# A change to a kernel

A Trainium2 kernel in Tile. Each change is traced through the code before it is run; then its result is given, and at the end why.

## The inputs

From the reference program:

~~~python
D_MODEL = 1024
BATCH = 1
SEQ = 256
DEPTH = 2
N_MIXERS = 2
BLOCK_Q = 128
DA_HEADS = 8
DA_HEAD_DIM = 64
SB_HEADS = 16
SB_HEAD_DIM = 64
REL_BUCKETS = 32
REL_MAX_DIST = 128
MOE_GROUPS = 4
MOE_EXPERTS_PER_GROUP = 8
MOE_TOP_K = 2
MOE_HIDDEN = 512
N_EXPERTS = MOE_GROUPS * MOE_EXPERTS_PER_GROUP
DEEPNORM_ALPHA = (2 * DEPTH) ** 0.25
DEEPNORM_BETA = (8 * DEPTH) ** -0.25
LN_EPS = 1e-5
RMS_EPS = 1e-6
NEG_INF = -1e30
N_DA_LAYERS = (DEPTH + 1) // 2
N_SB_LAYERS = DEPTH // 2
kernel_name = "hybrid_diffattn_stickbreak_hmoe_deepnorm"
~~~

The reference program's inputs, by name, type and shape:

~~~text
x: float32 [1, 256, 1024]
rel_table: float32 [32, 8]
da_wq: float32 [1, 1024, 1024]
da_wk: float32 [1, 1024, 1024]
da_wv: float32 [1, 1024, 1024]
da_wo: float32 [1, 1024, 1024]
da_lq1: float32 [1, 64]
da_lk1: float32 [1, 64]
da_lq2: float32 [1, 64]
da_lk2: float32 [1, 64]
da_subln_g: float32 [1, 128]
sb_wq: float32 [1, 1024, 1024]
sb_wk: float32 [1, 1024, 1024]
sb_wv: float32 [1, 1024, 1024]
sb_wo: float32 [1, 1024, 1024]
ln_mix_g: float32 [2, 1024]
ln_mix_b: float32 [2, 1024]
ln_ffn_g: float32 [2, 1024]
ln_ffn_b: float32 [2, 1024]
moe_w_group: float32 [2, 1024, 4]
moe_b_group: float32 [2, 4]
moe_w_expert: float32 [2, 1024, 32]
moe_b_expert: float32 [2, 32]
moe_w1: float32 [2, 32, 1024, 512]
moe_w3: float32 [2, 32, 1024, 512]
moe_w2: float32 [2, 32, 512, 1024]
~~~

## The kernel

This version passes the check below.

~~~python
import math
from contextlib import ExitStack
import concourse.bass as bass
import concourse.tile as tile
from concourse import mybir
from concourse._compat import with_exitstack
F32 = mybir.dt.float32
F32R = mybir.dt.float32r
BF = mybir.dt.bfloat16
I32 = mybir.dt.int32
AF = mybir.ActivationFunctionType
OP = mybir.AluOpType
AX = mybir.AxisListType
ET = mybir.EngineType
P = 128
D = 1024
S = 256
NT = S // P
KC = D // P
DEPTH = 2
N_EXP = 32
N_GRP = 4
EPG = 8
HID = 512
BUCKETS = 32
MAX_DIST = 128
ALPHA = (2 * DEPTH) ** 0.25
LAM_INIT = 0.8 - 0.6 * math.exp(0.0)
NEG = -1e30
CAP = 64
GRP = 256 // CAP
VEC = 384
RING = 12
@with_exitstack
def trunk(ctx: ExitStack, tc: tile.TileContext, a, out, dbg=None):
    nc = tc.nc
    ctx.enter_context(tc.manual_schedule())
    cp = ctx.enter_context(tc.tile_pool(name="cp", bufs=1))
    pS = ctx.enter_context(tc.tile_pool(name="pS", bufs=2, space=bass.MemoryType.PSUM))
    pA = ctx.enter_context(tc.tile_pool(name="pA", bufs=2, space=bass.MemoryType.PSUM))
    pY = ctx.enter_context(tc.tile_pool(name="pY", bufs=2, space=bass.MemoryType.PSUM))
    dr = ctx.enter_context(tc.tile_pool(name="dr", bufs=1, space=bass.MemoryType.DRAM))
    rg = ctx.enter_context(tc.tile_pool(name="rg", bufs=RING))
    def bankS():
        return pS.tile([P, 2, 512], F32, name="bS")
    def bankA():
        return pA.tile([P, 512], F32, name="bA")
    def bankY():
        return pY.tile([P, 512], F32, name="bY")
    stream = []
    def add_cols(w, h, i):
        v = w.rearrange("(k p) n -> p k n", p=P)
        stream.append((v[:, 4 * i:4 * i + 4, h * 512:(h + 1) * 512], 4, 512))
    for layer in range(DEPTH):
        pre = "da" if layer == 0 else "sb"
        for nm, h in (("_wq", 0), ("_wk", 0), ("_wq", 1), ("_wk", 1), ("_wv", 0), ("_wv", 1)):
            for i in range(2):
                add_cols(a[pre + nm][0], h, i)
        for i in range(2):
            for h in range(2):
                add_cols(a[pre + "_wo"][0], h, i)
        for e in range(N_EXP):
            v1 = a["moe_w1"][layer, e].rearrange("(k p) n -> p k n", p=P)
            v3 = a["moe_w3"][layer, e].rearrange("(k p) n -> p k n", p=P)
            v2 = a["moe_w2"][layer, e].rearrange("(c p) n -> p c n", p=P)
            for i in range(2):
                stream.append((v1[:, 4 * i:4 * i + 4], 4, 512))
                stream.append((v3[:, 4 * i:4 * i + 4], 4, 512))
            for i in range(2):
                stream.append((v2[:, 2 * i:2 * i + 2], 2, 1024))
    ring = {}
    state = {"issued": 0, "used": 0}
    def issue():
        n = state["issued"]
        if n == len(stream):
            return
        src, g, w = stream[n]
        t = rg.tile([P, 2048], F32, name="w").rearrange("p (g w) -> p g w", g=g)
        nc.sync.dma_start(t, src)
        ring[n] = t
        state["issued"] = n + 1
    def take(n):
        n0 = state["used"]
        state["used"] = n0 + n
        return [ring.pop(n0 + i) for i in range(n)]
    def refill(n):
        for _ in range(n):
            issue()
    tab = cp.tile([BUCKETS, 8], F32, name="tab")
    nc.sync.dma_start(tab, a["rel_table"])
    oneh0 = ctx.enter_context(tc.tile_pool(name="oneh", bufs=1))
    oneh = oneh0.tile([BUCKETS, VEC], F32, name="oneh")
    nc.sync.dma_start(oneh, a["c_bucket"])
    x = cp.tile([P, NT, D], F32, name="x")
    xv = a["x"][0].rearrange("(t p) d -> p t d", p=P)
    for t in range(NT):
        nc.sync.dma_start(x[:, t, :], xv[:, t, :])
    refill(4)
    jp = cp.tile([P, P], F32, name="jp")
    nc.gpsimd.iota(jp, pattern=[[1, P]], base=0, channel_multiplier=-1, allow_small_or_imprecise_dtypes=True)
    ident = cp.tile([P, P], F32, name="ident")
    nc.vector.tensor_scalar(ident, jp, 0.0, None, op0=OP.is_equal)
    identb = cp.tile([P, P], BF, name="identb")
    nc.vector.tensor_scalar(identb, jp, 0.0, None, op0=OP.is_equal)
    upb = cp.tile([P, P], BF, name="upb")
    nc.vector.tensor_scalar(upb, jp, 0.0, None, op0=OP.is_gt)
    oneb = cp.tile([P, P], BF, name="oneb")
    nc.vector.memset(oneb, 1.0)
    negu = cp.tile([P, P], F32, name="negu")
    nc.vector.tensor_scalar(negu, jp, 0.0, -1.0, op0=OP.is_le, op1=OP.mult)
    negone = cp.tile([P, P], F32, name="negone")
    nc.vector.memset(negone, -1.0)
    maskb = cp.tile([P, P], BF, name="maskb")
    nc.vector.tensor_scalar(maskb, jp, 0.0, NEG, op0=OP.is_le, op1=OP.mult)
    scaled = cp.tile([P, P], F32, name="scaled")
    nc.vector.tensor_scalar(scaled, ident, ALPHA, None, op0=OP.mult)
    io = cp.tile([P, 256], F32, name="io")
    nc.gpsimd.iota(io, pattern=[[1, 256]], base=1, channel_multiplier=0, allow_small_or_imprecise_dtypes=True)
    wt8 = cp.tile([P, 8], F32, name="wt8")
    nc.gpsimd.iota(wt8, pattern=[[-1, 8]], base=8, channel_multiplier=0, allow_small_or_imprecise_dtypes=True)
    flip = cp.tile([P, P], F32, name="flip")
    nc.gpsimd.iota(flip, pattern=[[1, P]], base=-(P - 1), channel_multiplier=1, allow_small_or_imprecise_dtypes=True)
    nc.vector.tensor_scalar(flip, flip, 0.0, None, op0=OP.is_equal)
    mhalf = cp.tile([P, 16], F32, name="mhalf")
    nc.vector.memset(mhalf, -0.5)
    wr = cp.tile([P, KC, 36], F32, name="wr")
    rb = cp.tile([P, 36], F32, name="rb")
    def row(ap, n):
        return bass.AP(tensor=ap.tensor, offset=ap.offset, ap=[[0, P], [1, n]])
    def load_layer(layer):
        nc.sync.dma_start(wr[:, :, 0:4], a["moe_w_group"][layer].rearrange("(k p) n -> p k n", p=P))
        nc.sync.dma_start(wr[:, :, 4:36], a["moe_w_expert"][layer].rearrange("(k p) n -> p k n", p=P))
        nc.sync.dma_start(rb[:, 0:4], row(a["moe_b_group"][layer], 4))
        nc.sync.dma_start(rb[:, 4:36], row(a["moe_b_expert"][layer], 32))
    def ln_stats(st, t, h, src):
        nc.vector.bn_stats(st[t][:, h, :], src)
    def ln_tiles():
        return [sm.tile([P, 2, 6], F32, name=f"st{t}") for t in range(NT)]
    def ln_scale(st, t):
        mv = sm.tile([P, 2], F32, name="mv")
        rs = sm.tile([P, 1], F32, name="rs")
        nc.vector.bn_aggr(mv, st[t])
        nc.vector.tensor_scalar(rs, mv[:, 1:2], 1e-5, None, op0=OP.add)
        nc.gpsimd.tensor_tensor(rs, rs, mhalf[:, 0:1], op=OP.pow)
        return mv, rs
    def ln_apply(t, src, mv, rs, gt):
        for h in range(2):
            c = slice(h * 512, (h + 1) * 512)
            nc.vector.scalar_tensor_tensor(x[:, t, c], src[h], mv[:, 0:1], gt[0][:, c], op0=OP.subtract, op1=OP.mult)
        z = x[:, t, :]
        nc.vector.scalar_tensor_tensor(z, z, rs, gt[1], op0=OP.mult, op1=OP.add)
    def halves(t):
        return [x[:, t, 0:512], x[:, t, 512:D]]
    sm = ctx.enter_context(tc.tile_pool(name="sm", bufs=2))
    def transpose_x(put):
        for t in range(NT):
            for k in range(0, KC, 4):
                ps = bankA()
                for kk in range(4):
                    nc.tensor.transpose(ps[:, kk * P:(kk + 1) * P], x[:, t, (k + kk) * P:(k + kk + 1) * P], ident)
                put(t, k, ps.rearrange("p (k n) -> p k n", k=4))
    def attention(layer, ph):
        def split(dh, dl, src, pool=False):
            (nc.vector.tensor_copy if pool else nc.scalar.copy)(dh, src)
            (nc.gpsimd if pool else nc.vector).tensor_tensor(dl, src, dh.bitcast(F32), op=OP.subtract)
        xh = ph.tile([P, KC, S], F32R, name="xh")
        xl = ph.tile([P, KC, S], F32R, name="xl")
        nc.scalar.preload_act_table_set("natural_log_exp_and_others")
        transpose_x(lambda t, k, ps: split(xh[:, k:k + 4, t * P:(t + 1) * P], xl[:, k:k + 4, t * P:(t + 1) * P], ps))
        oh, ol = {}, {}
        hold = {}
        def put_o(c, ps, scale=None):
            i = c // 4
            if c % 4 == 0:
                oh[i] = ph.tile([P, 4, S], F32R, name=("oh", "xh")[i])
                ol[i] = ph.tile([P, 4, S], F32R, name=("ol", "xl")[i])
            dh, dl = oh[i][:, c % 4, :], ol[i][:, c % 4, :]
            if scale is None:
                split(dh, dl, ps)
            else:
                nc.scalar.activation(dh, ps, AF.Copy, scale=scale)
                nc.vector.scalar_tensor_tensor(dl, ps, scale, dh.bitcast(F32), op0=OP.mult, op1=OP.subtract)
        npiece = [0]
        def piece():
            n = npiece[0]
            if n == 32:
                return None
            npiece[0] = n + 1
            if n % 2 == 0:
                hold["w"], = take(1)
            j = n % 2
            src = hold["w"][:, 2 * j:2 * j + 2, :]
            wh = ph.tile([P, 2, 512], F32R, name="wh", bufs=3)
            wl = ph.tile([P, 2, 512], F32R, name="wl", bufs=3)
            split(wh, wl, src, pool=n % 2 == 1)
            if j:
                refill(1)
            return wh, wl
        def proj_T(ps, k0, wh, wl):
            for cb in range(4):
                o = ps[cb // 2][:, (cb % 2) * 256:(cb % 2) * 256 + 256]
                cs = slice(cb * P, (cb + 1) * P)
                for kk in range(2):
                    k = k0 + kk
                    nc.tensor.matmul(o, wh[:, kk, cs], xh[:, k, :], start=k == 0 and cb % 2 == 0, stop=False,
                                     skip_group_check=True)
                    nc.tensor.matmul(o, wh[:, kk, cs], xl[:, k, :], start=False, stop=False, skip_group_check=True)
                    nc.tensor.matmul(o, wl[:, kk, cs], xh[:, k, :], start=False, stop=k == KC - 1,
                                     skip_group_check=True)
        def proj_N(ps, sh, sl, k0, c0, wh, wl):
            for t in range(NT):
                ts = slice(t * P, (t + 1) * P)
                for kk in range(2):
                    k = k0 + kk
                    c = c0 + kk
                    nc.tensor.matmul(ps[t], sh[:, c, ts], wh[:, kk, :], start=k == 0, stop=False)
                    nc.tensor.matmul(ps[t], sh[:, c, ts], wl[:, kk, :], start=False, stop=False)
                    nc.tensor.matmul(ps[t], sl[:, c, ts], wh[:, kk, :], start=False, stop=k == KC - 1)
        run = (diff_heads if layer == 0 else stick_heads)(ph, put_o)
        side = run.plan
        ahead = [piece(), piece()]
        acc = {}
        for u in range(32):
            ahead.append(piece())
            cur = ahead.pop(0)
            if u < 24:
                kind, q = divmod(u, 4)
                if q == 0:
                    ps = [bankA(), bankA()]
                if kind < 4:
                    proj_T(ps, 2 * q, *cur)
                else:
                    proj_N(ps, xh, xl, 2 * q, 2 * q, *cur)
                if q == 3:
                    if kind < 4:
                        d = ph.tile([P, 4, S], F32, name="qk"[kind % 2] + "T", bufs=2 - kind % 2)
                        for b in range(2):
                            sv = ps[b].rearrange("p (k n) -> p k n", k=2)
                            if kind % 2 == 0:
                                nc.scalar.mul(d[:, 2 * b:2 * b + 2, :], sv, 0.125)
                            else:
                                nc.vector.tensor_copy(d[:, 2 * b:2 * b + 2, :], sv)
                        (run.q, run.k)[kind % 2].append(d)
                    else:
                        v = ph.tile([P, NT, 512], F32, name="v")
                        nc.vector.tensor_copy(v[:, 0, :], ps[0])
                        nc.scalar.copy(v[:, 1, :], ps[1])
                        run.v.append(v)
            else:
                i, r = divmod(u - 24, 4)
                h, q = divmod(r, 2)
                if i == 0 and q == 0:
                    if h == 0:
                        acc[h] = [bankA(), bankA()]
                    else:
                        b2 = bankS()
                        acc[h] = [b2[:, 0], b2[:, 1]]
                proj_N(acc[h], oh[i], ol[i], 4 * i + 2 * q, 2 * q, *cur)
            if u == 24:
                gt = []
                for nm in ("ln_mix_g", "ln_mix_b"):
                    g = ph.tile([P, D], F32, name="qT", bufs=2)
                    nc.scalar.dma_start(g, row(a[nm][layer], D))
                    gt.append(g)
            for f, *args in side.get(u, []):
                f(*args)
            if u in (29, 31):
                h = (u - 29) // 2
                if h == 0:
                    st = ln_tiles()
                    sc = []
                for t in range(NT):
                    z = halves(t)[h]
                    nc.vector.scalar_tensor_tensor(z, z, ALPHA, acc[h][t], op0=OP.mult, op1=OP.add)
                    ln_stats(st, t, h, z)
                    if h:
                        sc.append(ln_scale(st, t))
                if h:
                    for t in range(NT):
                        ln_apply(t, halves(t), *sc[t], gt)
    class Heads:
        def __init__(self):
            self.q, self.k, self.v = [], [], []
    def diff_heads(ph, put_o):
        R = Heads()
        lq = ph.tile([P, 4, 64], F32, name="lq")
        for i, nm in enumerate(("da_lq1", "da_lk1", "da_lq2", "da_lk2")):
            nc.sync.dma_start(lq[:, i, :], row(a[nm], 64))
        sg = ph.tile([P, 1], F32, name="sg")
        nc.sync.dma_start(sg, a["da_subln_g"].rearrange("o p -> p o"))
        ps = bankY()
        nc.tensor.matmul(ps[0:8, 0:VEC], tab, oneh, start=True, stop=True)
        vec = ph.tile([8, VEC], F32, name="vec")
        nc.vector.tensor_copy(vec, ps[0:8, 0:VEC])
        nc.vector.memset(vec[:, S:], NEG)
        scr = dr.tile([8, VEC], F32, name="scr")
        nc.sync.dma_start(scr, vec)
        btr = []
        for i in range(2):
            br = ph.tile([P, 4, S], F32, name=("oh", "ol")[i])
            nc.sync.dma_start(br, bass.AP(tensor=scr.tensor, offset=scr.offset + 4 * i * VEC,
                                          ap=[[1, P], [VEC, 4], [1, S]]))
            btr.append(br)
        refill(RING - 4)
        load_layer(0)
        nlam = ph.tile([P, 1], F32, name="nlam")
        def prepare():
            pr = ph.tile([P, 2, 64], F32, name="pr")
            nc.vector.tensor_tensor(pr, lq[:, 0:4:2, :], lq[:, 1:4:2, :], op=OP.mult)
            ls = ph.tile([P, 2], F32, name="ls")
            nc.vector.reduce_sum(ls, pr, axis=AX.X)
            nc.scalar.activation(ls, ls, AF.Exp)
            nc.vector.tensor_tensor(nlam, ls[:, 1:2], ls[:, 0:1], op=OP.subtract)
            nc.vector.tensor_scalar(nlam, nlam, -LAM_INIT, None, op0=OP.add)
            nc.vector.tensor_scalar(sg, sg, 1.0 - LAM_INIT, None, op0=OP.mult)
        def bias(i):
            if i % 2 == 0:
                R.bt = ph.tile([P, 4, S], F32, name="bt")
            ps = bankY()
            nc.tensor.matmul(ps, flip, btr[i // 2][:, 2 * (i % 2):2 * (i % 2) + 2, :].rearrange("p h n -> p (h n)"),
                             start=True, stop=True)
            nc.scalar.copy(R.bt[:, 2 * (i % 2):2 * (i % 2) + 2, :], ps.rearrange("p (h n) -> p h n", h=2))
        cols = (slice(0, 128), slice(128, 384))
        bcol = (slice(128, 256), slice(0, 256))
        held = {}
        def s1(h):
            sc = bankS()
            qT, kT = R.q[h // 4], R.k[h // 4]
            for t in range(NT):
                for c in range(2):
                    pr_ = slice(c * 64, c * 64 + 64)
                    nc.tensor.matmul(sc[:, c, cols[t]], qT[pr_, h % 4, t * P:(t + 1) * P],
                                     kT[pr_, h % 4, 0:(t + 1) * P], start=True, stop=True)
            p = ph.tile([P, 2, VEC], F32, name="f3", bufs=2)
            mx = sm.tile([P, 2, NT], F32, name="mx")
            ss = sm.tile([P, 2, NT], F32, name="ss")
            for c in range(2):
                for t in range(NT):
                    nc.vector.tensor_tensor_reduce(p[:, c, cols[t]], sc[:, c, cols[t]], R.bt[:, h % 4, bcol[t]],
                                                   1.0, NEG, OP.add, OP.max, mx[:, c, t:t + 1])
            nc.vector.tensor_scalar(mx, mx, -1.0, None, op0=OP.mult)
            for c in range(2):
                for t in range(NT):
                    nc.scalar.activation(p[:, c, cols[t]], p[:, c, cols[t]], AF.Exp, bias=mx[:, c, t:t + 1],
                                         accum_out=ss[:, c, t:t + 1])
            held[h] = p, ss
        def s2(h):
            p, ss = held.pop(h)
            ri = sm.tile([P, 2, NT], F32, name="ri", bufs=6)
            cf = sm.tile([P, NT], F32, name="cf")
            nc.vector.reciprocal(ri, ss)
            nc.vector.scalar_tensor_tensor(cf, ss[:, 0, :], nlam, ri[:, 1, :], op0=OP.mult, op1=OP.mult)
            at = ph.tile([P, VEC], F32, name="at", bufs=3)
            for t in range(NT):
                nc.vector.scalar_tensor_tensor(at[:, cols[t]], p[:, 1, cols[t]], cf[:, t:t + 1], p[:, 0, cols[t]],
                                               op0=OP.mult, op1=OP.add)
            held[h] = at, ri
        def s3(h):
            at, ri = held.pop(h)
            ps = bankY()
            for b in range(3):
                nc.tensor.transpose(ps[:, b * P:(b + 1) * P], at[:, b * P:(b + 1) * P], ident)
            aT = ph.tile([P, VEC], F32, name="aT", bufs=5)
            nc.scalar.copy(aT, ps[:, 0:VEC])
            held[h] = aT, ri
        def s4(h):
            aT, ri = held.pop(h)
            v = R.v[h // 4]
            if h % 4 == 0:
                R.o = ph.tile([P, NT, 512], F32, name="o")
            po = bankY()
            hs = slice((h % 4) * P, (h % 4 + 1) * P)
            nc.tensor.matmul(po[:, 0:P], aT[:, 0:P], v[:, 0, hs], start=True, stop=True)
            nc.tensor.matmul(po[:, P:2 * P], aT[:, P:2 * P], v[:, 0, hs], start=True, stop=False)
            nc.tensor.matmul(po[:, P:2 * P], aT[:, 2 * P:3 * P], v[:, 1, hs], start=False, stop=True)
            nc.vector.tensor_tensor(R.o[:, :, hs], po[:, 0:256].rearrange("p (t n) -> p t n", t=NT),
                                    ri[:, 0, :, None].to_broadcast([P, NT, P]), op=OP.mult)
        def norm(t):
            ov = R.o[:, t, :].rearrange("p (h n) -> p h n", h=4)
            sq = ph.tile([P, 4, P], F32, name="f3", bufs=2)
            ms = sm.tile([P, 4], F32, name="ms")
            nc.scalar.activation(sq, ov, AF.Square)
            nc.vector.reduce_sum(ms, sq, axis=AX.X)
            nc.vector.tensor_scalar(ms, ms, 1.0 / P, 1e-6, op0=OP.mult, op1=OP.add)
            nc.gpsimd.tensor_tensor(ms, ms, mhalf[:, 0:4], op=OP.pow)
            nc.vector.tensor_tensor(ov, ov, ms[:, :, None].to_broadcast([P, 4, P]), op=OP.mult)
        def turn(h):
            ps = bankY()
            for t in range(NT):
                nc.tensor.transpose(ps[:, t * P:(t + 1) * P], R.o[:, t, (h % 4) * P:(h % 4 + 1) * P], ident)
            put_o(h, ps[:, 0:256], sg)
        R.plan = {u: [] for u in range(32)}
        for u, f, *args in (
                (4, prepare), (5, bias, 0), (6, bias, 1), (15, bias, 2), (15, bias, 3),
                (8, s1, 0), (9, s1, 1), (10, s2, 0), (11, s1, 2), (11, s2, 1), (11, s3, 0), (12, s3, 1), (13, s1, 3),
                (13, s2, 2), (14, s3, 2), (15, s2, 3), (16, s1, 4), (16, s3, 3), (17, s1, 5), (18, s2, 4), (19, s1, 6),
                (19, s2, 5), (20, s4, 0), (20, s4, 1), (20, s4, 2), (20, s4, 3), (20, s1, 7), (20, s3, 4), (21, s2, 6),
                (21, norm, 0), (21, s3, 5), (22, s2, 7), (22, norm, 1), (22, s3, 6), (23, turn, 0), (23, turn, 1),
                (23, turn, 2), (23, turn, 3), (23, s3, 7), (24, s4, 4), (24, s4, 5), (24, s4, 6), (24, s4, 7),
                (25, norm, 0), (25, norm, 1), (27, turn, 4), (27, turn, 5), (27, turn, 6), (27, turn, 7)):
            R.plan[u].append((f,) + tuple(args))
        return R
    def stick_heads(ph, put_o):
        R = Heads()
        held = {}
        def l1(c):
            zs = bankS()
            qT, kT = R.q[c // 4], R.k[c // 4]
            for b in range(2):
                for j in range(2):
                    hr = slice(j * 64, j * 64 + 64)
                    o = zs[:, j, 0:256] if b == 0 else zs[:, j, 256:384]
                    nc.tensor.matmul(o, kT[hr, c % 4, b * P:(b + 1) * P], qT[hr, c % 4, b * P:S], start=b == 0,
                                     stop=False, skip_group_check=True)
            for j in range(2):
                nc.tensor.matmul(zs[:, j, 0:P], identb, maskb, start=False, stop=False, skip_group_check=True)
                nc.tensor.matmul(zs[:, j, 256:384], identb, maskb, start=False, stop=False, skip_group_check=True)
            l = ph.tile([P, 2, VEC], F32, name="l", bufs=2)
            nc.scalar.activation(l, zs[:, :, 0:VEC], AF.Abs)
            nc.scalar.activation(l, l, AF.Exp, scale=-1.0)
            nc.scalar.activation(l, l, AF.Ln, bias=1.0)
            held[c] = zs, l
        def l2(c):
            zs, l = held[c]
            nc.vector.scalar_tensor_tensor(l, zs[:, :, 0:VEC], 0.0, l, op0=OP.max, op1=OP.add)
        def l3(c):
            zs, sps = held.pop(c)
            for j in range(2):
                z, sp = zs[:, j], sps[:, j]
                nc.tensor.matmul(z[:, 0:256], negu, sp[:, 0:256], start=False, stop=False, skip_group_check=True)
                nc.tensor.matmul(z[:, 256:384], negu, sp[:, 256:384], start=False, stop=False, skip_group_check=True)
                nc.tensor.matmul(z[:, P:256], negone, sp[:, 256:384], start=False, stop=True, skip_group_check=True)
            w = ph.tile([P, 2, VEC], F32, name="wt", bufs=5)
            nc.scalar.activation(w, zs[:, :, 0:VEC], AF.Exp)
            held[c] = w
        def l4(c):
            ws = held.pop(c)
            v = R.v[c // 4]
            ps = bankY()
            for b in range(2):
                for j in range(2):
                    hc = slice((c % 4) * P + j * 64, (c % 4) * P + j * 64 + 64)
                    o = ps[j * 64:(j + 1) * 64, b * P:256]
                    nc.tensor.matmul(o, v[:, b, hc], ws[:, j, 0:256] if b == 0 else ws[:, j, 256:384],
                                     start=b == 0, stop=b == 1, skip_group_check=True)
            put_o(c, ps[:, 0:256])
        R.plan = {u: [] for u in range(32)}
        for c in range(8):
            R.plan[8 + 2 * c].append((l1, c))
            R.plan[10 + 2 * c] += [(l2, c), (l3, c)]
        for u, c in ((20, 0), (20, 1), (21, 2), (21, 3), (24, 4), (24, 5), (25, 6), (26, 7)):
            R.plan[u].append((l4, c))
        return R
    def moe(layer, ph):
        xT = ph.tile([P, KC, S], F32, name="xg", bufs=2)
        transpose_x(lambda t, k, ps: (nc.scalar.copy if k else nc.vector.tensor_copy)(
            xT[:, k:k + 4, t * P:(t + 1) * P], ps))
        xh = ph.tile([P, NT, D], F32R, name="xh")
        xl = ph.tile([P, NT, D], F32R, name="xl")
        for t in range(NT):
            nc.scalar.copy(xh[:, t, :], x[:, t, :])
            nc.gpsimd.tensor_tensor(xl[:, t, :], x[:, t, :], xh[:, t, :].bitcast(F32), op=OP.subtract)
        ps = bankY()
        for t in range(NT):
            for k in range(KC):
                nc.tensor.matmul(ps[:, t * 36:(t + 1) * 36], xT[:, k, t * P:(t + 1) * P], wr[:, k, :],
                                 start=k == 0, stop=k == KC - 1)
        lg = ph.tile([P, NT, 36], F32, name="lg")
        nc.vector.tensor_tensor(lg, ps[:, 0:72].rearrange("p (t n) -> p t n", t=NT),
                                rb[:, None, :].to_broadcast([P, NT, 36]), op=OP.add)
        def sml(n, nm, dt=F32):
            return ph.tile([P, NT, n], dt, name=nm)
        def first_max(src, n, nm):
            m = sml(1, nm + "m")
            nc.vector.reduce_max(m, src, axis=AX.X)
            h = sml(n, nm + "h")
            nc.vector.tensor_tensor(h, src, m.to_broadcast([P, NT, n]), op=OP.is_equal)
            nc.vector.tensor_tensor(h, h, wt8[:, None, 8 - n:].to_broadcast([P, NT, n]), op=OP.mult)
            m2 = sml(1, nm + "n")
            nc.vector.reduce_max(m2, h, axis=AX.X)
            nc.vector.tensor_tensor(h, h, m2.to_broadcast([P, NT, n]), op=OP.is_equal)
            return m, h
        gm, gh = first_max(lg[:, :, 0:4], 4, "g")
        tmp = ph.tile([P, NT, N_GRP, EPG], F32, name="tmp")
        ghb = gh[:, :, :, None].to_broadcast([P, NT, N_GRP, EPG])
        nc.vector.tensor_tensor(tmp, lg[:, :, 4:36].rearrange("p t (g e) -> p t g e", g=N_GRP), ghb, op=OP.mult)
        sel = sml(EPG, "sel")
        nc.vector.reduce_sum(sel, tmp.rearrange("p t g e -> p t e g"), axis=AX.X)
        m1, h1 = first_max(sel, 8, "a")
        nc.vector.scalar_tensor_tensor(sel, h1, NEG, sel, op0=OP.mult, op1=OP.add)
        m2, h2 = first_max(sel, 8, "b")
        m8 = sml(8, "m8")
        nc.vector.tensor_tensor(m8, h1, h2, op=OP.add)
        mk = ph.tile([P, NT, N_GRP, EPG], BF, name="mk")
        nc.vector.tensor_tensor(mk, ghb, m8[:, :, None, :].to_broadcast([P, NT, N_GRP, EPG]), op=OP.mult)
        mk = mk.rearrange("p t g e -> p t (g e)")
        ps = bankY()
        nc.tensor.matmul(ps[:, 0:32], upb, mk[:, 0, :], start=True, stop=True)
        nc.tensor.matmul(ps[:, 32:64], oneb, mk[:, 0, :], start=True, stop=False)
        nc.tensor.matmul(ps[:, 32:64], upb, mk[:, 1, :], start=False, stop=True)
        nc.tensor.matmul(ps[:, 64:96], oneb, mk[:, 0, :], start=True, stop=False)
        nc.tensor.matmul(ps[:, 64:96], oneb, mk[:, 1, :], start=False, stop=True)
        pos = sml(N_EXP, "pos")
        nc.vector.scalar_tensor_tensor(pos, ps[:, 0:64].rearrange("p (t e) -> p t e", t=NT), 1.0, mk,
                                       op0=OP.add, op1=OP.mult)
        cnt = ph.tile([1, N_EXP], I32, name="cnt")
        gate = ph.tile([P, NT, N_GRP, EPG], F32, name="gate")
        def finish_gates():
            nc.vector.tensor_copy(cnt, ps[0:1, 64:96])
            ge = sml(4, "ge")
            nc.vector.tensor_tensor(ge, lg[:, :, 0:4], gm.to_broadcast([P, NT, 4]), op=OP.subtract)
            ex = sml(1, "ex")
            nc.vector.tensor_tensor(ex, m2, m1, op=OP.subtract)
            nc.scalar.activation(ge, ge, AF.Exp)
            nc.scalar.activation(ex, ex, AF.Exp)
            nc.scalar.preload_act_table_set("silu_and_others")
            gs = sml(1, "gs")
            nc.vector.reduce_sum(gs, ge, axis=AX.X)
            den = sml(1, "den")
            nc.vector.scalar_tensor_tensor(den, ex, 1.0, gs, op0=OP.add, op1=OP.mult)
            w1 = sml(1, "w1")
            nc.vector.reciprocal(w1, den)
            w2 = sml(1, "w2")
            nc.vector.tensor_tensor(w2, ex, w1, op=OP.mult)
            g8 = sml(8, "g8")
            g8b = sml(8, "g8b")
            nc.vector.tensor_tensor(g8, h1, w1.to_broadcast([P, NT, 8]), op=OP.mult)
            nc.vector.tensor_tensor(g8b, h2, w2.to_broadcast([P, NT, 8]), op=OP.mult)
            nc.vector.tensor_tensor(g8, g8, g8b, op=OP.add)
            nc.vector.tensor_tensor(gate, ghb, g8[:, :, None, :].to_broadcast([P, NT, N_GRP, EPG]), op=OP.mult)
        acc = []
        for t in range(NT):
            b2 = bankS()
            acc.append([b2[:, 0], b2[:, 1]])
        def gather(g):
            oh = ph.tile([P, NT, GRP, CAP], F32R, name="oh", bufs=2)
            for t in range(NT):
                nc.vector.tensor_tensor(oh[:, t], io[:, None, 0:CAP].to_broadcast([P, GRP, CAP]),
                                        pos[:, t, g * GRP:(g + 1) * GRP, None].to_broadcast([P, GRP, CAP]),
                                        op=OP.is_equal)
            xg = ph.tile([P, KC, GRP * CAP], F32, name="xg", bufs=2)
            for k in range(0, KC, 2):
                ps = bankA()
                for kk in range(2):
                    c = slice((k + kk) * P, (k + kk + 1) * P)
                    n = 0
                    for t in range(NT):
                        for part in (xh, xl):
                            nc.tensor.matmul(ps[:, kk * 256:kk * 256 + 256], part[:, t, c],
                                             oh[:, t].rearrange("p e c -> p (e c)"), start=n == 0, stop=n == 3)
                            n += 1
                (nc.scalar.copy if k % 4 else nc.vector.tensor_copy)(
                    xg[:, k:k + 2, :], ps.rearrange("p (k n) -> p k n", k=2))
            return xg
        def combine(gT, yh, yl, last=False):
            for t in range(NT):
                for h in range(2):
                    c = slice(h * 512, (h + 1) * 512)
                    nc.tensor.matmul(acc[t][h], gT[:, t * P:(t + 1) * P], yh[:, c], start=False, stop=False,
                                     skip_group_check=True)
                    nc.tensor.matmul(acc[t][h], gT[:, t * P:(t + 1) * P], yl[:, c], start=False, stop=last,
                                     skip_group_check=True)
        def gates(e, ids, tag):
            rep = list(ids.shape[1:])
            gg = ph.tile([P, NT] + rep, F32, name="gg" + tag, bufs=1 if tag else 2)
            for t in range(NT):
                nc.vector.tensor_scalar(gg[:, t], ids, pos[:, t, e:e + 1], None, op0=OP.is_equal)
            ps = bankA()
            for t in range(NT):
                g = gg[:, t] if len(rep) == 1 else gg[:, t].rearrange("p a b -> p (a b)")
                nc.tensor.transpose(ps[:, t * P:(t + 1) * P], g, ident)
            for t in range(NT):
                g = gg[:, t] if len(rep) == 1 else gg[:, t].rearrange("p a b -> p (a b)")
                nc.tensor.matmul(ps[:, S:S + 1], g, gate[:, t, e:e + 1], start=t == 0, stop=t == NT - 1)
            gT = ph.tile([P, S], F32R, name="gT" + tag, bufs=1 if tag else 2)
            nc.scalar.copy(gT, ps[:, 0:S])
            gs = ph.tile([P, 1], F32, name="gv" + tag, bufs=1 if tag else 2)
            nc.vector.tensor_copy(gs, ps[:, S:S + 1])
            return gT, gs
        def narrow(e, xs, ids, C, w1, w3, w2, fill, tag, between=None):
            nt = P // C
            W = 2 * HID // nt
            nch = W // P
            ps = bankA()
            for k in range(KC):
                for j in range(nt):
                    w = (w1, w3)[2 * j // nt][k // 4]
                    j2 = j % (nt // 2)
                    nc.tensor.matmul(ps[j * C:(j + 1) * C, 0:W], xs(k), w[:, k % 4, j2 * W:(j2 + 1) * W],
                                     start=k == 0, stop=k == KC - 1, skip_group_check=True, tile_position=(0, j * C))
            u = ph.tile([P, W], F32, name="u" + tag)
            nc.vector.tensor_copy(u[:, 0:256], ps[:, 0:256])
            if W > 256:
                nc.scalar.copy(u[:, 256:W], ps[:, 256:W])
            gT, gs = gates(e, ids[:, None, :].to_broadcast([P, nt, C]), tag)
            if between is not None:
                between()
            ps = bankA()
            for c in range(nch):
                nc.tensor.transpose(ps[:, c * P:(c + 1) * P], u[:, c * P:(c + 1) * P], ident)
            pv = ps[:, 0:W].rearrange("p (c n) -> p c n", c=nch)
            fill()
            s = ph.tile([P, nch, 64], F32, name="s" + tag)
            nc.scalar.activation(s, pv[:, :, 0:64], AF.Silu)
            hT = ph.tile([P, nt // 2, nch, C], F32, name="hT" + tag)
            for h in range(nt // 2):
                nc.vector.tensor_tensor(hT[:, h], s[:, :, h * C:(h + 1) * C], pv[:, :, 64 + h * C:64 + (h + 1) * C],
                                        op=OP.mult)
            hT = hT.rearrange("p h c n -> p (h c) n")
            yt = "m" if tag else ""
            yh = ph.tile([P, D], F32R, name="yh" + yt)
            yl = ph.tile([P, D], F32R, name="yl" + yt)
            per = 4 // nt
            for h in range(2):
                ps = bankY()
                c = slice(h * 512, (h + 1) * 512)
                for i in range(per):
                    for j in range(nt):
                        m = j * per + i
                        nc.tensor.matmul(ps[j * C:(j + 1) * C, :], hT[:, m], w2[m // 2][:, m % 2, c],
                                         start=i == 0, stop=i == per - 1, skip_group_check=True,
                                         tile_position=(0, j * C))
                nc.scalar.activation(yh[:, c], ps, AF.Copy, scale=gs)
                nc.vector.scalar_tensor_tensor(yl[:, c], ps, gs, yh[:, c].bitcast(F32), op0=OP.mult, op1=OP.subtract)
            return gT, yh, yl
        def gather_over(e, ids, n, tag):
            oh = ph.tile([P, NT, n], F32, name="oh" + tag)
            for t in range(NT):
                nc.vector.tensor_scalar(oh[:, t], ids, pos[:, t, e:e + 1], None, op0=OP.is_equal)
            xg = ph.tile([P, KC, n], F32, name="xg" + tag)
            g = min(KC, 512 // n)
            for k in range(0, KC, g):
                ps = bankA()
                for kk in range(g):
                    for t in range(NT):
                        nc.tensor.matmul(ps[:, kk * n:(kk + 1) * n], x[:, t, (k + kk) * P:(k + kk + 1) * P],
                                         oh[:, t], start=t == 0, stop=t == NT - 1)
                (nc.scalar.copy if k else nc.vector.tensor_copy)(
                    xg[:, k:k + g, :], ps[:, 0:g * n].rearrange("p (k n) -> p k n", k=g))
            return xg
        def more(e, b0, C, w1, w3, w2):
            ids = io[:, b0:b0 + C]
            tag = f"m{C}"
            xg = gather_over(e, ids, C, tag)
            combine(*narrow(e, lambda k: xg[:, k, :], ids, C, w1, w3, w2, lambda: None, tag))
        xg = gather(0)
        finish_gates()
        gate = gate.rearrange("p t g e -> p t (g e)")
        if dbg:
            dbg(f"gate{layer}", gate)
            dbg(f"pos{layer}", pos)
        gt = []
        rows = ph.tile([P, D], F32, name="rows")
        for i, nm in enumerate(("ln_ffn_g", "ln_ffn_b")):
            nc.scalar.dma_start(rows[32 * i:32 * i + 1, :], a[nm][layer:layer + 1, :])
            g = ph.tile([P, D], F32, name="gb", bufs=2)
            nc.gpsimd.partition_broadcast(g, rows[32 * i:32 * i + 1, :], channels=P)
            gt.append(g)
        if layer + 1 < DEPTH:
            load_layer(layer + 1)
        pend = None
        for e in range(N_EXP):
            if e and e % GRP == 0:
                xg = nxt
            w = take(6)
            w1, w3, w2 = (w[0], w[2]), (w[1], w[3]), (w[4], w[5])
            def fill():
                if pend is not None:
                    combine(*pend)
            es = slice((e % GRP) * CAP, (e % GRP + 1) * CAP)
            def overflow():
                n = nc.values_load(cnt[0:1, e:e + 1], engines=[ET.PE, ET.Activation, ET.DVE], min_val=0, max_val=S)
                with tc.If(n > 64):
                    more(e, 64, 64, w1, w3, w2)
                    with tc.If(n > 128):
                        more(e, 128, 64, w1, w3, w2)
                        with tc.If(n > 192):
                            more(e, 192, 64, w1, w3, w2)
            if e == 0:
                for t in range(NT):
                    for h in range(2):
                        nc.tensor.matmul(acc[t][h], scaled, x[:, t, h * 512:(h + 1) * 512], start=True, stop=False,
                                         skip_group_check=True)
            pend = narrow(e, lambda k: xg[:, k, es], io[:, 0:CAP], CAP, w1, w3, w2, fill, "", overflow)
            refill(6)
            if e % GRP == GRP - 2 and e + 2 < N_EXP:
                nxt = gather(e // GRP + 1)
        combine(*pend, last=True)
        st = ln_tiles()
        sc = []
        for t in range(NT):
            for h in range(2):
                ln_stats(st, t, h, acc[t][h])
            sc.append(ln_scale(st, t))
        for t in range(NT):
            ln_apply(t, acc[t], *sc[t], gt)
    for layer in range(DEPTH):
        with tc.tile_pool(name=f"at{layer}", bufs=1) as ph:
            attention(layer, ph)
        if dbg:
            dbg(f"mix{layer}", x)
        with tc.tile_pool(name=f"moe{layer}", bufs=1) as ph:
            moe(layer, ph)
        if dbg:
            dbg(f"ffn{layer}", x)
    ov = out[0].rearrange("(t p) d -> p t d", p=P)
    for t in range(NT):
        nc.sync.dma_start(ov[:, t, :], x[:, t, :])
_INS = ["x", "rel_table", "da_wq", "da_wk", "da_wv", "da_wo", "da_lq1", "da_lk1", "da_lq2", "da_lk2", "da_subln_g",
        "sb_wq", "sb_wk", "sb_wv", "sb_wo", "ln_mix_g", "ln_mix_b", "ln_ffn_g", "ln_ffn_b",
        "moe_w_group", "moe_b_group", "moe_w_expert", "moe_b_expert", "moe_w1", "moe_w3", "moe_w2"]
def _buckets():
    import numpy as np
    n = np.maximum(255 - np.arange(VEC), 0)
    exact = BUCKETS // 2
    big = exact + (np.log(np.maximum(n, 1).astype(np.float32) / exact) / math.log(MAX_DIST / exact)
                   * (BUCKETS - exact)).astype(np.int32)
    b = np.where(n < exact, n, np.minimum(big, BUCKETS - 1))
    return (np.arange(BUCKETS)[:, None] == b[None, :]).astype(np.float32)
def _build(inputs, dbg_make=None):
    import numpy as _np
    import concourse.bacc as _bacc
    import concourse.tile as _tile
    from concourse import mybir as _mybir
    nc = _bacc.Bacc("TRN2", target_bir_lowering=False, num_devices=1)
    arrays, args = {}, {}
    for name in _INS + ["c_bucket"]:
        a = _buckets() if name == "c_bucket" else _np.ascontiguousarray(inputs[name])
        arrays[f"in_{name}_dram"] = a
        args[name] = nc.dram_tensor(f"in_{name}_dram", a.shape, _mybir.dt.from_np(a.dtype), kind="ExternalInput").ap()
    out = nc.dram_tensor("out_0_dram", (1, S, D), F32, kind="ExternalOutput").ap()
    with _tile.TileContext(nc) as tc:
        trunk(tc, args, out, dbg_make(nc) if dbg_make else None)
    return nc, arrays
def kernel(**inputs):
    from concourse.bass_utils import run_bass_kernel_spmd as _run
    nc, arrays = _build(inputs)
    r = _run(nc, [arrays], core_ids=[0])
    return r.results[0]["out_0_dram"]
~~~

## The check

Each version is built for the chip and then run in the instruction-level simulator with its race detector on. The run must end, and the outputs must be finite and agree with the reference within bounds. A version can fail by a data race, a semaphore race, a deadlock, NaN or inf, wrong values, a read of memory that it has not written, or a refusal by the build. The simulator fills memory that was never written with NaN and refuses most reads of bytes that still belong to an earlier tile. Tile gives a tile its slot at its first write; tiles of one tag take their slots in the order in which the code first writes them, while other ready work may be reordered; a deadlock over slots is found when the kernel is built. The race detector takes semaphore waits and drains, with what follows from them, as order. Queue order serves between TensorE's matmuls and transposes, except in the row-tile case below; on another engine it does not order a compute instruction's write after an earlier compute instruction's read, whatever the distance. It also counts as data races, when nothing orders them, two engines on one PSUM bank and 32-partition quadrant, reads included; two matmuls from different row tiles of one tiling mode into one bank and quadrant; and two Pool instructions in which different Q7 cores both read or both write the same 16 partitions, the cores being counted from each operand's start partition. A wait on an engine's compute instruction covers its earlier compute instructions. Most reads of SBUF or PSUM bytes last written under another tensor's name are refused, padding included.

## Change 1, to the kernel above

~~~diff
--- before.py
+++ after.py
@@ -539,7 +539,8 @@
                                         pos[:, t, g * GRP:(g + 1) * GRP, None].to_broadcast([P, GRP, CAP]),
                                         op=OP.is_equal)
             xg = ph.tile([P, KC, GRP * CAP], F32, name="xg", bufs=2)
-            for k in range(0, KC, 2):
+            def step(i):
+                k = 2 * i
                 ps = bankA()
                 for kk in range(2):
                     c = slice((k + kk) * P, (k + kk + 1) * P)
@@ -549,9 +550,9 @@
                             nc.tensor.matmul(ps[:, kk * 256:kk * 256 + 256], part[:, t, c],
                                              oh[:, t].rearrange("p e c -> p (e c)"), start=n == 0, stop=n == 3)
                             n += 1
-                (nc.scalar.copy if k % 4 else nc.vector.tensor_copy)(
+                (nc.scalar.copy if i % 2 else nc.vector.tensor_copy)(
                     xg[:, k:k + 2, :], ps.rearrange("p (k n) -> p k n", k=2))
-            return xg
+            return xg, step
         def combine(gT, yh, yl, last=False):
             for t in range(NT):
                 for h in range(2):
@@ -560,18 +561,19 @@
                                      skip_group_check=True)
                     nc.tensor.matmul(acc[t][h], gT[:, t * P:(t + 1) * P], yl[:, c], start=False, stop=last,
                                      skip_group_check=True)
-        def gates(e, ids, tag):
-            rep = list(ids.shape[1:])
-            gg = ph.tile([P, NT] + rep, F32, name="gg" + tag, bufs=1 if tag else 2)
-            for t in range(NT):
-                nc.vector.tensor_scalar(gg[:, t], ids, pos[:, t, e:e + 1], None, op0=OP.is_equal)
+        def marks(e, ids, tag):
+            n = ids.shape[1]
+            gg = ph.tile([P, NT, P // n, n], F32, name="gg" + tag, bufs=1 if tag else 2)
+            for t in range(NT):
+                nc.vector.tensor_scalar(gg[:, t], ids[:, None, :].to_broadcast([P, P // n, n]), pos[:, t, e:e + 1],
+                                        None, op0=OP.is_equal)
+            return gg.rearrange("p t a b -> p t (a b)")
+        def gates(e, gg, tag):
             ps = bankA()
             for t in range(NT):
-                g = gg[:, t] if len(rep) == 1 else gg[:, t].rearrange("p a b -> p (a b)")
-                nc.tensor.transpose(ps[:, t * P:(t + 1) * P], g, ident)
-            for t in range(NT):
-                g = gg[:, t] if len(rep) == 1 else gg[:, t].rearrange("p a b -> p (a b)")
-                nc.tensor.matmul(ps[:, S:S + 1], g, gate[:, t, e:e + 1], start=t == 0, stop=t == NT - 1)
+                nc.tensor.transpose(ps[:, t * P:(t + 1) * P], gg[:, t], ident)
+            for t in range(NT):
+                nc.tensor.matmul(ps[:, S:S + 1], gg[:, t], gate[:, t, e:e + 1], start=t == 0, stop=t == NT - 1)
             gT = ph.tile([P, S], F32R, name="gT" + tag, bufs=1 if tag else 2)
             nc.scalar.copy(gT, ps[:, 0:S])
             gs = ph.tile([P, 1], F32, name="gv" + tag, bufs=1 if tag else 2)
@@ -581,6 +583,7 @@
             nt = P // C
             W = 2 * HID // nt
             nch = W // P
+            gg = marks(e, ids, tag)
             ps = bankA()
             for k in range(KC):
                 for j in range(nt):
@@ -588,13 +591,13 @@
                     j2 = j % (nt // 2)
                     nc.tensor.matmul(ps[j * C:(j + 1) * C, 0:W], xs(k), w[:, k % 4, j2 * W:(j2 + 1) * W],
                                      start=k == 0, stop=k == KC - 1, skip_group_check=True, tile_position=(0, j * C))
+            if between is not None:
+                between()
             u = ph.tile([P, W], F32, name="u" + tag)
             nc.vector.tensor_copy(u[:, 0:256], ps[:, 0:256])
             if W > 256:
                 nc.scalar.copy(u[:, 256:W], ps[:, 256:W])
-            gT, gs = gates(e, ids[:, None, :].to_broadcast([P, nt, C]), tag)
-            if between is not None:
-                between()
+            gT, gs = gates(e, gg, tag)
             ps = bankA()
             for c in range(nch):
                 nc.tensor.transpose(ps[:, c * P:(c + 1) * P], u[:, c * P:(c + 1) * P], ident)
@@ -643,7 +646,9 @@
             tag = f"m{C}"
             xg = gather_over(e, ids, C, tag)
             combine(*narrow(e, lambda k: xg[:, k, :], ids, C, w1, w3, w2, lambda: None, tag))
-        xg = gather(0)
+        xg, step = gather(0)
+        for i in range(4):
+            step(i)
         finish_gates()
         gate = gate.rearrange("p t g e -> p t (g e)")
         if dbg:
@@ -660,8 +665,11 @@
             load_layer(layer + 1)
         pend = None
         for e in range(N_EXP):
-            if e and e % GRP == 0:
-                xg = nxt
+            if e % GRP == 0:
+                if e:
+                    xg = nxt
+                if e + GRP < N_EXP:
+                    nxt, step = gather(e // GRP + 1)
             w = take(6)
             w1, w3, w2 = (w[0], w[2]), (w[1], w[3]), (w[4], w[5])
             def fill():
@@ -683,8 +691,8 @@
                                          skip_group_check=True)
             pend = narrow(e, lambda k: xg[:, k, es], io[:, 0:CAP], CAP, w1, w3, w2, fill, "", overflow)
             refill(6)
-            if e % GRP == GRP - 2 and e + 2 < N_EXP:
-                nxt = gather(e // GRP + 1)
+            if e // GRP + 1 < N_EXP // GRP:
+                step(e % GRP)
         combine(*pend, last=True)
         st = ln_tiles()
         sc = []
~~~

### Trace

1. The hunks, in order.
 - `gather`: the `k` loop becomes `step(i)` with `k = 2 * i`; touches pool tags `oh`, `xg` and the `bA` bank. The copy selector becomes `i % 2`. It returns `xg, step`.
 - `marks` splits the `gg` writes out of `gates`; `gg` is `[P, NT, P // n, n]`, same tag and bufs.
 - `narrow`: `marks` runs first, then the up-projection into a `bA` bank, then `between()`, then `u`, then `gates`.
 - `gather(0)` is followed by four `step` calls.
 - The expert loop calls `gather(e // GRP + 1)` at `e % GRP == 0` and `step(e % GRP)` after `refill(6)`.

2. `step` indices. `CAP = 64`, `GRP = 4`, `KC = 8`. i = 0..3 gives k = 0, 2, 4, 6, the same values as `range(0, KC, 2)`. The old selector `k % 4` was 0, 2, 0, 2; `i % 2` is 0, 1, 0, 1. Engines alternate the same way. Each step writes `xg[:, k:k + 2, :]`, so four steps cover all eight chunks.

3. Is every chunk of `nxt` written before it is read? At e = 0 `nxt, step = gather(1)`; steps 0, 1, 2, 3 follow e = 0, 1, 2, 3. At e = 4 `xg = nxt`, complete, and `gather(2)` rebinds `step`. Middle: at e = 14 the condition is 3 + 1 < 8, so step(2) of group 4. Last: at e = 24 `28 < 32` holds and group 7 is begun; e = 24..27 run its steps; at e = 28 `xg = nxt`, no new gather, and `7 + 1 < 8` is false, so no step. `step` reads its own local `xg` and `oh`, so the outer rebinding does not reach it.

4. Slots of `xg`, two. First writes come in the order xT, group 0, group 1, group 2. Group 1 is first written in step(0) after e = 0; xT's last reader was the router matmul, long before. Group 2 is first written after the narrow of e = 4; group 0's last reader is e = 3's up-projection, since the overflow expert uses its own tag `xgm64`. No wait runs backwards.

5. Slots of `oh`, two. Group 1's tile is written at e = 0 beside group 0's. Group 2's is written at e = 4, when group 0's four steps have all been traced. The release depends on all accessors, and these precede. Closed.

6. `marks`. `ids` is `io[:, 0:64]`, so n = 64 and the tile is `[P, 2, 2, 64]`; the output `gg[:, t]` is `[P, 2, 64]` and the input is broadcast to the same shape. The scalar `pos[:, t, e:e + 1]` is `[P, 1]` F32. The rearranged view gives `[P, 128]` per t, what the transpose and the gate matmul took before. For an overflow, `io[:, 64:128]` has the same n with tag `ggm64`. All SBUF on VectorE, legal. `gg` of expert e lives until `gates`, and e + 1's `marks` comes after that, with two slots. The broadcast now comes from `marks`, and `narrow` hands over plain `ids`; the call in `more` still passes a `[P, 64]` slice.

7. Does moving `between()` starve the `bA` tag? The outer up-projection bank, call it A, is written by
`nc.tensor.matmul(ps[j * C:(j + 1) * C, 0:W], ...)`
before the If and read by `nc.vector.tensor_copy(u[:, 0:256], ps[:, 0:256])` and the ScalarE copy after it. So A cannot be released inside the If. One other slot, B, remains.
 Inside `more(e, 64, ...)`: `gather_over` has g = min(8, 512 // 64) = 8, so one bank, finished by one copy to `xgm64`. The inner `narrow` then takes an up-projection bank; with `between` None, its `u` copies follow directly. `gates` takes a bank, read by the copies to `gT` and `gs`. The transposes take a bank, read by the Silu and the one multiply. That is four tiles, each dead before the next one's first write. One slot suffices if a tile takes a free slot. If slots rotated strictly, the inner up-projection would fall on A and wait for `u`, after the If: a cycle.

8. Which holds? Tile gives a slot at the first write and allocates from a pool of free slots. At the inner up-projection's first write the `gather_over` bank has its readers already traced, so B is the slot that is released and A stays with its tile. First writes remain in code order: A, then B's four occupants, nested levels likewise, then the outer `gates` bank. The nested Ifs at 128 and 192 repeat the same four. No cycle follows from the printed lines, though this is the one place resting on free-slot allocation.

9. Other banks across the If. `bankY`: the previous expert's two down-projection banks were read into `yh`/`yl` before this narrow; the inner narrow's two fit. `bankS`: `acc` is held as before; the inner `combine` adds with `start=False`, and at e = 0 the `scaled` matmuls with `start=True` are traced before `narrow`. The inner matmuls write B and `bY`, so no `first_mm` reaches A: the Trainium skill's PSUM page states that it clears bits only in the bank and quadrants written. A's data is complete before the If in any case.

10. Names in the If. `pend` is read by `fill` only in the outer narrow, before reassignment; the inner one passes `lambda: None`. Tags `um64`, `sm64`, `hTm64`, `yhm` remain separate from the outer's. The overflow needs `gate`, written by `finish_gates`, and `cnt`, likewise earlier. Weights `w1`, `w3`, `w2` are refilled only after narrow; their later readers are tracked.

11. Bank sharing between engines. Each step's bank is written by TensorE, then read by one engine, with Tile's dependency between; `u` copies by VectorE and ScalarE would meet on A only if W > 256. W = 2 * 512 // 2 = 512, so both read A: columns 0:256 and 256:512, same quadrants. Tile serializes two engines on one bank of a tensor, so the pair is ordered whichever side of the If it stands on.

12. Space: no tag gains bytes or slots; `gg` is 2 * 128 * 4 = 1024 bytes per slot, as before.

13. Weighing. Step values, slots of `oh` and `xg`, and operand shapes close. The riskiest access is the outer `ps` read after the overflow If, closed by the inner banks living one at a time in the other free slot. A slot deadlock at build is the remaining risk; the forecast is a pass.

Verdict before the run: it passes the check (chance of passing: 72 in 100).

### Result

The version deadlocked.

~~~text
DeadlockException: Deadlock detected!
Tile w_1889 (needed by I-1890, InstDMACopy from kernel.py::79) is waiting for a slot of tag 'w' (without tag= or offset=, a tile's tag is its name) of pool 'rg' (bufs=12); all of that tag's slots are held by w_1037, w_1111, w_1203, w_1252, w_1308, w_435, w_515, w_597, w_696, w_784, w_872, w_930.
Tile bA_1593 (needed by I-1588, BassTileConditionalBlock from kernel.py::681) is waiting for a slot of tag 'bA' (without tag= or offset=, a tile's tag is its name) of pool 'pA' (bufs=2); only 1 of that tag's slots is held (by bA_1559), but this control-flow block can't start until as many are free as its body uses.
If the tiles on a line above must be live at the same time, raise bufs= for their tag or give some of them another tag.
  line 745, in kernel: nc, arrays = _build(inputs)
  line 740, in _build: with _tile.TileContext(nc) as tc:
~~~

## Trying a fix

Tile bA_1593 is wanted by I-1588, the block at line 681, `with tc.If(n > 64):`. One of two `bA` slots is held, by bA_1559, and the block still cannot start, so its body is counted at two. Step 8 reckoned that one free slot would serve the four banks in turn; the block needs its slots free on entry. bA_1559 is likely the outer up-projection bank: change 1 put `between()` ahead of the `u` copies, its last readers, which follow the block. That closes the cycle. The `w` line follows from it: w_1889 waits among twelve held weights whose last readers lie in or behind the block. A repair must finish with the bank before the If. Calling `between()` directly after both copies does so and keeps it ahead of `gates`.

~~~diff
--- before.py
+++ after.py
@@ -592,10 +592,10 @@
                     nc.tensor.matmul(ps[j * C:(j + 1) * C, 0:W], xs(k), w[:, k % 4, j2 * W:(j2 + 1) * W],
                                      start=k == 0, stop=k == KC - 1, skip_group_check=True, tile_position=(0, j * C))
-            if between is not None:
-                between()
             u = ph.tile([P, W], F32, name="u" + tag)
             nc.vector.tensor_copy(u[:, 0:256], ps[:, 0:256])
             if W > 256:
                 nc.scalar.copy(u[:, 256:W], ps[:, 256:W])
+            if between is not None:
+                between()
             gT, gs = gates(e, gg, tag)
             ps = bankA()
~~~

Both copies now precede the If, so the up-projection bank can be released and both `bA` slots are free at entry. The outer `gates` bank is first written after the block. `u` and `gg` stay live across it, but the overflow uses `um64` and `ggm64`, so no slot or byte is added. The remaining risk is a fault hidden by the failed build, in the `gather` steps now spread across Ifs; their `oh` and `xg` slots count out, so a pass is likely. Chance of passing: 88 in 100.

The patched version passed the check.

The run confirms that the build completes and the check passes with `between()` after both copies; the patched version was not run on a chip. The printed code names bA_1559: of the `bA` tiles first written ahead of the block, only the outer up-projection bank has a reader behind it. The patch cures the fault. It gives up only the overflow's place ahead of the `u` copies; `marks`, the spread steps and the place ahead of `gates` stay. Calling `between()` before the up-projection's first matmul looks possible too, but was not run; so "A repair must finish with the bank before the If" is too strong, since it is enough that the bank is not live across the block.

## Why change 1 failed

The message gives the deciding rule for a tag like `bA` here, all of whose tiles in the body are first written there: a control-flow block cannot start until as many slots of the tag are free as its body uses. What counts is the demand of the whole body at entry, even where its tiles would be dead one after another. The demand is in slots and not in tiles: the body draws four `bA` tiles at each of three levels, and the patched version still builds with two slots.

Before the change both copies and `gates` stood ahead of `between()`, so no `bA` bank was live across the overflow block.

On a chip. The build stops while the instructions are being ordered, so no program exists and nothing reaches a chip.

The trace in hindsight. Step 7 put the right question and had the right facts: A cannot be released inside the If, and four `bA` tiles are taken at each level of the body. It then assumed "One slot suffices if a tile takes a free slot". Step 8 closed on that and admitted that it rested on free-slot allocation; its conclusion that no cycle follows is false, since the block needs more than the one free slot at entry. Step 13 used it again to close the riskiest access, though it still named a slot deadlock at build as the remaining risk.

The exact entry rule first appears in the message. The printed code still showed the danger: `bufs=2` for `pA`, one bank held over `between()`, and a body drawing repeatedly on the same tag, where the old order had held none. Step 9's statement that the inner matmuls write B and `bY` describes an execution that was never built. The checks of `step`, of the `oh` and `xg` slots and of `marks` agree with the code, and the patched version, which keeps those parts, passed.

To carry over. When a change moves a conditional block between a tile's write and its last read, count the slots of that tag still free at the block's entry against the slots that the block's body draws as a whole. That its tiles are dead one after another does not show that one free slot is enough.
